# A change to a kernel

A Trainium2 kernel in raw Bass. Each change is traced through the code before it is run; then its result is given, and at the end why.

## The inputs

From the reference program:

~~~python
D_MODEL = 1024
BATCH = 1
SEQ = 1024
DEPTH = 1
DEC_BATCH = 8
DEC_SEQ = 4
PAST_LEN = 2048
PAGE_SIZE = 128
D_MIX = D_MODEL
D_SSM = D_MIX // 2
D_DIFF = D_MIX - D_SSM
P_SSM = 64
H_SSM = D_SSM // P_SSM
N_STATE = 128
SSM_GROUPS = 2
HEADS_PER_GROUP = H_SSM // SSM_GROUPS
CONV_W = 4
CONV_DIM = D_SSM + 2 * SSM_GROUPS * N_STATE
SSD_CHUNK = 128
DH_DIFF = 64
H_DIFF = D_DIFF // (2 * DH_DIFF)
Q_BLOCK = 128
N_BUCKETS = 32
REL_MAX_DIST = 128
N_KEYS = 128
N_EXPERTS = N_KEYS * N_KEYS
PEER_HEADS = 8
PEER_TOPK = 16
D_KEY = 256
PEER_BLOCK = 128
PLE_DIM = 256
IN_COLS = D_SSM + CONV_DIM + H_SSM + 3 * D_DIFF
SPLIT_AT = (D_SSM, D_SSM + CONV_DIM, D_SSM + CONV_DIM + H_SSM,
            D_SSM + CONV_DIM + H_SSM + D_DIFF, D_SSM + CONV_DIM + H_SSM + 2 * D_DIFF)
NEG_INF = -1e30
RMS_EPS = 1e-6
kernel_name = 'hybrid_ssd_diffattn_peer_step'
~~~

The reference program's inputs, by name, type and shape:

~~~text
x_prompt: float32 [1, 1024, 1024]
x_sample: float32 [8, 4, 1024]
cache_k: float32 [1, 160, 128, 4, 2, 64]
cache_v: float32 [1, 160, 128, 4, 128]
state_ssm: float32 [1, 8, 8, 64, 128]
state_conv: float32 [1, 8, 3, 1024]
page_table: int32 [8, 16]
p_prompt: float32 [1, 1, 1024, 256]
p_sample: float32 [1, 8, 4, 256]
g_mix: float32 [1, 1024]
w_in: float32 [1, 1024, 3080]
conv_w: float32 [1, 4, 1024]
conv_b: float32 [1, 1024]
dt_bias: float32 [1, 8]
a_log: float32 [1, 8]
d_skip: float32 [1, 8]
g_ssm_norm: float32 [1, 512]
lam_q1: float32 [1, 64]
lam_k1: float32 [1, 64]
lam_q2: float32 [1, 64]
lam_k2: float32 [1, 64]
g_diff_norm: float32 [1, 128]
rel_bias: float32 [32, 4]
w_out: float32 [1, 1024, 1024]
g_ffn: float32 [1, 1024]
w_query: float32 [1, 1024, 2048]
sub_keys: float32 [1, 2, 128, 128]
expert_u: float32 [1, 16384, 1024]
expert_v: float32 [1, 16384, 1024]
w_ple: float32 [1, 256, 1024]
w_ple_gate: float32 [1, 1024, 1024]
g_ple: float32 [1, 1024]
g_final: float32 [1024]
~~~

## The kernel

This version passes the check below. Parts that the changes do not touch are left out, as marked.

~~~python
# ... lines 1 to 3 stand in the diff
from concourse import mybir
F32 = mybir.dt.float32
I32 = mybir.dt.int32
U32 = mybir.dt.uint32
ALU = mybir.AluOpType
ACT = mybir.ActivationFunctionType
AX_X = mybir.AxisListType.X
ds = bass.ds
P = 128
D = 1024
KT = D // P
SEQ = 1024
PT = SEQ // P
NT = PT + 1
DEC_B, DEC_S = 8, 4
DEC = DEC_B * DEC_S
REP = P // DEC
D_SSM = 512
HS, PS, NS = 8, 64, 128
G = 2
CONV_W = 4
CONV_DIM = 1024
HD, DH = 4, 64
DV = 512
IN_COLS = 3080
C_Z, C_X, C_DT, C_Q, C_K, C_V = 0, 512, 1536, 1544, 2056, 2568
PAGES, PAGE = 16, 128
PAST = PAGES * PAGE
NEG = -1e30
EPS = 1e-6
LAM_INIT = 0.8 - 0.6 * math.exp(0.0)
X_OFF = PAST + DEC_S - 1
LINE = 3200
FAN = 2 * SEQ - 1
FAN_AT = X_OFF - (SEQ - 1)
KEYS = 128
PH, TOPK = 8, 16
SLOTS = PH * TOPK
PLE = 256
class Stage:
    def __init__(self, nc, ctx, tag):
        self.nc, self.ctx, self.tag, self.sems, self.pool_sems = nc, ctx, tag, {}, []
    def sb(self, name, shape, dt=F32):
        return self.ctx.enter_context(self.nc.sbuf_tensor(f"{self.tag}_{name}", shape, dt))
    def ps(self, name, shape, dt=F32):
        return self.ctx.enter_context(self.nc.psum_tensor(f"{self.tag}_{name}", shape, dt))
    def sem(self, name):
        s = self.ctx.enter_context(self.nc.semaphore(f"{self.tag}_{name}"))
        self.sems[name] = s
        return s
    def pool_sem(self, name):
        s = self.sem(name)
        self.pool_sems.append(s)
        return s
    def end_pass(self):
        nums = [s.num for s in self.sems.values()]
        if self.pool_sems:
            own = [s.num for s in self.pool_sems]
            self.nc.gpsimd.dma_reset(range(min(own), max(own) + 1))
        self.nc.multi_engine_barrier(list(self.nc.engines), sems_to_clear=range(min(nums), max(nums) + 1))
class Tally:
    def __init__(self, eng, sem):
        self.eng, self.sem, self.n = eng, sem, 0
    def did(self, ins):
        self.n += 1
        ins.then_inc(self.sem, 1)
        return self.n
    def settle(self):
        self.eng.wait_ge(self.sem, self.n)
    def step(self, ins):
        self.did(ins)
        self.settle()
        return self.n
def rows_of(vec, n=P):
    return vec.rearrange("(a n) -> a n", a=1).to_broadcast([n, vec.shape[0]])
def spread(vec, n=P):
    flat = vec.flatten()
    return bass.AP(flat.tensor, flat.offset, [[0, n], [1, flat.shape[-1]]])
def wide(ap, shape):
    return ap.unsqueeze(len(ap.shape)).to_broadcast(shape)
class Tables:
# ... lines 85 to 103 left out
    def vector(self, dve):
# ... lines 105 to 112 left out
        for n, (a, w) in enumerate(self.chunks):
            dve.wait_ge(self.line_mm, n + 1)
            v.did(dve.tensor_tensor(self.below[:, a:a + w], self.ps[n % 2][0:HD, 0:w], self.below[:, a:a + w], ALU.add))
    def tensor(self, pe):
        pe.wait_ge(self.v_done, 4)
        for n, (a, w) in enumerate(self.chunks):
# ... lines 119 to 124 left out
def project(nc, t, early):
    with ExitStack() as ctx:
# ... lines 127 to 129 left out
        st = Stage(nc, ctx, "pj")
        w = st.sb("w", [P, KT, IN_COLS])
        g = st.sb("g", [P, D])
        ident = st.sb("ident", [P, P])
        x = st.sb("x", [P, D])
        sq = st.sb("sq", [P, D])
        a = st.sb("a", [P, D])
# ... lines 137 to 157 left out
        def norm_act(act):
# ... lines 159 to 161 left out
            root(act, rs[:], ssq[:], D, eps[:]).then_inc(rooted, 1)
# ... lines 163 to 173 left out
        def take(act, dve=None):
            eng, half = (act, 0) if dve is None else (dve, 1)
            eng.wait_ge(turned, 1)
# ... lines 177 to 180 left out
        with ExitStack() as brief:
            tables = Tables(nc, brief, t, bank[0:2])
            with nc.Block() as block:
# ... lines 184 to 190 left out
                def _(act):
# ... lines 192 to 194 left out
                    for n, (_, c0, cols, _) in enumerate(plan):
# ... lines 196 to 217 left out
        with nc.Fori(0, NT) as i:
            with nc.Block() as block:
                @block.sync
                def _(sp):
                    sp.dma_start(x[:], t["x_all"][ds((i + 1) * P, P), :]).then_inc(x_in, 16)
                    row = ds(i * P, P)
                    sp.wait_ge(out_a, 1)
                    sp.dma_start(t["k_all"][row, :], o_k[:]).then_inc(stored, 16)
                    sp.wait_ge(out_v, 1)
                    sp.dma_start(t["v_all"][row, :], o_v[:]).then_inc(stored, 16)
                    sp.wait_ge(out_a, 2)
                    sp.dma_start(t["qT"][row, :], o_q[:]).then_inc(stored, 16)
                    sp.wait_ge(k_taken, 1)
                    sp.dma_start(t["kT"][row, :], o_kT[:]).then_inc(stored, 16)
                    sp.wait_ge(out_v, 2)
                    sp.dma_start(t["z"][row, :], o_z[:]).then_inc(stored, 16)
# ... lines 234 to 237 left out
                    sp.dma_start(t["dt"][row, :], o_dt[:]).then_inc(stored, 16)
# ... lines 239 to 262 left out
                def _(pe):
                    for n, (name, c0, cols, _) in enumerate(plan):
# ... lines 265 to 293 left out
def ssd(nc, t, sample):
    R, NB = (DEC, DEC_B) if sample else (P, 1)
    HALF = NS * 2
    with ExitStack() as ctx:
        st = Stage(nc, ctx, "ss" if sample else "sp")
# ... lines 299 to 353 left out
        def load(sp, row, i, beside=False):
# ... lines 355 to 365 left out
            sp.dma_start(dt_raw[:], t["dt"][row, :]).then_inc(z_in, 16)
            if beside:
                sp.wait_ge(gate_ready, 1)
            sp.dma_start(z[:], t["z"][row, :]).then_inc(z_in, 16)
# ... lines 370 to 412 left out
        class Inner:
            def __init__(self, beside):
                self.beside = beside
            def after(self, eng, sem, n):
                if self.beside:
                    eng.wait_ge(sem, n)
# ... lines 419 to 516 left out
        class Outer:
            @staticmethod
            def sync(sp, row):
# ... lines 520 to 527 left out
                else:
                    sp.dma_start(t["mix"][row, 0:D_SSM], y[:]).then_inc(stored, 16)
# ... lines 530 to 607 left out
        def outer_block(row):
            with nc.Block() as block:
                @block.sync
                def _(sp):
                    Outer.sync(sp, row)
# ... lines 613 to 681 left out
class Early:
# ... lines 683 to 686 left out
        st = Stage(self.stage.nc, ctx, "eb")
# ... lines 688 to 690 left out
    def fetch(self, eng, t, first, count):
        n_pool = t["cache_v"].shape[0]
        for j in range(count):
            page = eng.value_load(self.pages[0:1, ds(first + j, 1)], min_val=0, max_val=n_pool - 1)
            for dst, src, sem in ((self.kT, t["cache_kT"], self.k_in), (self.val, t["cache_v"], self.v_in)):
                eng.dma_start(dst[:, ds(first + j, 1), :].rearrange("p a n -> p (a n)"),
                              src[ds(page, 1), :, :].rearrange("a p n -> p (a n)")).then_inc(sem, 16)
def attend_prompt(nc, t, early):
    with ExitStack() as ctx:
        lasting = Stage(nc, ctx, "apl")
        rest_in = lasting.sem("rest_in")
        st = Stage(nc, ctx, "ap")
# ... lines 703 to 736 left out
        def load_head(eng, h, sem):
            cols = slice(h * P, (h + 1) * P)
            for dst, src in ((kT, t["kT"]), (qT, t["qT"])):
                eng.dma_start(dst[:, h, :].rearrange("p (j k) -> p j k", k=P),
                              src[0:SEQ, cols].rearrange("(j p) k -> p j k", p=P)).then_inc(sem, 16)
            eng.dma_start(bias[:, h, :], bass.AP(t["fan"].tensor, h * P * FAN + SEQ - 1 - (PT - 1) * P,
                                                 [[FAN - 1, P], [1, SEQ]])).then_inc(sem, 16)
            eng.dma_start(val[:, :, cols], t["v_all"][0:SEQ, cols].rearrange("(j p) e -> p j e", p=P)).then_inc(sem, 16)
# ... lines 745 to 937 left out
def attend_sample(nc, t, early):
    NR, NW = 2 * HD * DEC_S, HD * DEC_S
    NKEY = PAST + DEC_S
    with ExitStack() as ctx:
        st = Stage(nc, ctx, "as")
# ... lines 943 to 984 left out
        def new_keys(eng, b, slot):
            kt = t["kT"][SEQ:SEQ + P, :].rearrange("p (h q) -> p h q", h=HD)
            eng.dma_start(kN[slot][:], kt[:, :, ds(b * DEC_S, DEC_S)]).then_inc(k_in[slot], 16)
        def new_values(eng, b, slot, sem):
            eng.dma_start(vN[slot][:], t["v_all"][ds(SEQ + b * DEC_S, DEC_S), :]).then_inc(sem, 16)
        def fetch_keys(eng, b, slot):
            for p in range(PAGES):
                page = eng.value_load(pages[0:1, ds(b * PAGES + p, 1)], min_val=0, max_val=N_POOL - 1)
                eng.dma_start(kT[slot][:, p, :], k_pool[ds(page, 1), :, :].rearrange("a p n -> p (a n)")).then_inc(
                    k_in[slot], 16)
            new_keys(eng, b, slot)
        def fetch_values(eng, b, slot):
            for p in range(PAGES):
                page = eng.value_load(pages[0:1, ds(b * PAGES + p, 1)], min_val=0, max_val=N_POOL - 1)
                eng.dma_start(val[slot][:, p, :], v_pool[ds(page, 1), :, :].rearrange("a p n -> p (a n)")).then_inc(
                    v_in[slot], 16)
            new_values(eng, b, slot, v_in[slot])
# ... lines 1002 to 1099 left out
                                pe.wait_ge(k_in[0], FETCHED)
                                pe.wait_ge(maxed, 2)
                            make_scores(pe, 1 - j)
                        if j:
                            pe.wait_ge(mix_ready, 1)
                            pe.wait_ge(w_taken, 2)
                        for p in range(PAGES):
                            pe.matmul(p_w[:, p, :], s[j][:, p * PAGE:(p + 1) * PAGE], mix[j][:], start=True, stop=True)
                        pe.matmul(p_w[0:DEC_S, PAGES, :], s[j][:, PAST:], mix[j][:], start=True, stop=True).then_inc(
                            weighed, 1)
                        pe.wait_ge(w_taken, 2 * j + 2)
                        if j:
                            pe.wait_ge(v_in[1], FETCHED)
                            pe.wait_ge(o_taken, 1)
                        for p in range(PAGES):
                            pe.matmul(p_o[:], wT[:, p, :], val[j][:, p, :], start=(p == 0), stop=False)
                        pe.matmul(p_o[:], wT[0:DEC_S, PAGES, :], vN[j][:], start=False, stop=True).then_inc(mixed, 1)
                @block.vector
                def _(dve):
                    v = Tally(dve, v_done)
                    for j in range(ahead):
                        queries(dve, 2 * i + 1 + j, 1 - j)
                    for j in range(2):
                        if j < ahead:
                            if j:
                                dve.wait_ge(weighed, 1)
                            soften(dve, v, 1 - j, j)
                        dve.wait_ge(weighed, j + 1)
                        if j:
                            dve.wait_ge(mixed, 1)
                        dve.tensor_copy(wT[:, 0:PAGES, :], p_w[:, 0:PAGES, :]).then_inc(w_taken, 1)
                        dve.tensor_copy(wT[0:DEC_S, PAGES, :], p_w[0:DEC_S, PAGES, :]).then_inc(w_taken, 1)
                        dve.wait_ge(mixed, j + 1)
                        dve.tensor_copy(o_all[:, ds(2 * i + j, 1), :].rearrange("p a e -> p (a e)"), p_o[:]).then_inc(o_taken, 1)
                @block.scalar
                def _(act):
                    for j in range(ahead):
                        grow(act, 1 - j, j)
                @block.gpsimd
                def _(pool):
                    fetch_values(pool, 2 * i + 1, 1)
                    if not last:
                        pool.wait_ge(mixed, 1)
                        fetch_values(pool, 2 * i + 2, 0)
                        pool.wait_ge(v_in[0], FETCHED)
            st.end_pass()
        with nc.Fori(0, DEC_B // 2 - 1) as i:
            two_sequences(i, False)
        two_sequences(DEC_B // 2 - 1, True)
        with nc.Block() as block:
            @block.scalar
            def _(act):
                act.wait_ge(first, 16)
                for h in range(HD):
                    if h:
                        act.wait_ge(squared, h)
                    act.activation(sq[:], o[:, h, :], ACT.Square, accum_out=ssq[:, h:h + 1]).then_inc(squared, 1)
                act.wait_ge(squared, HD)
                root(act, rs[:], ssq[:], 2 * DH, eps[:DEC]).then_inc(rooted, 1)
            @block.vector
            def _(dve):
                v = Tally(dve, v_done)
                dve.wait_ge(first, 16)
                dve.wait_ge(rooted, 1)
                v.step(dve.reciprocal(rs[:], rs[:]))
                for h in range(HD):
                    dve.scalar_tensor_tensor(out=o[:, h, :], in0=o[:, h, :], scalar=rs[:, h:h + 1], in1=gd[:],
                                             op0=ALU.mult, op1=ALU.mult).then_inc(o_done, 1)
            @block.sync
            def _(sp):
                flat = o[:].rearrange("p h e -> p (h e)")
                for h in range(HD):
                    cols = slice(h * P, (h + 1) * P)
                    sp.dma_start(t["mix"][SEQ:SEQ + DEC, D_SSM + h * P:D_SSM + (h + 1) * P].rearrange(
                        "(b s) e -> s b e", s=DEC_S), o_all[h * DEC_S:(h + 1) * DEC_S, :, cols]).then_inc(consts, 16)
                sp.wait_ge(consts, 16 * HD)
                sp.dma_start(flat, t["mix"][SEQ:SEQ + DEC, D_SSM:]).then_inc(first, 16)
                sp.wait_ge(o_done, HD)
                for r in range(REP):
                    sp.dma_start(t["mix"][SEQ + r * DEC:SEQ + (r + 1) * DEC, D_SSM:], flat).then_inc(stored, 16)
# ... lines 1180 to 1190 stand in the diff
        wq = st.sb("wq", [P, KT, 2 * PH * KEYS])
        keysT = st.sb("keysT", [P, 2, KEYS])
        ident = st.sb("ident", [P, P])
        fold = st.sb("fold", [P, DEC])
        g = st.sb("g", [P, D])
# ... lines 1196 to 1202 stand in the diff
        dots = st.sb("dots", [P, SLOTS])
        act_out = st.sb("act_out", [P, SLOTS])
        coef = st.sb("coef", [P, SLOTS])
        diag = st.sb("diag", [P, DIAGS, P])
        h1_cur = st.sb("h1_cur", [P, D])
        h1 = st.sb("h1", [P, D])
        m = st.sb("m", [P, D])
        aT = st.sb("aT", [P, KT, P])
        ssq, rs = (st.sb(n, [P, 1]) for n in ("ssq", "rs"))
        qT = [st.sb(f"qT{k}", [P, 4, P]) for k in range(2)]
        s = st.sb("s", [P, 4, KEYS])
        s_less = st.sb("s_less", [P, 4, KEYS])
        top = st.sb("top", [P, 4, TOPK])
        top_i = st.sb("top_i", [P, 4, TOPK], U32)
        top_f = st.sb("top_f", [P, 4, TOPK])
        cand = st.sb("cand", [P, 2, TOPK, TOPK])
        cand_less = st.sb("cand_less", [P, 2, TOPK * TOPK])
        best = st.sb("best", [P, 2, TOPK])
        pos = st.sb("pos", [P, 2 * TOPK], U32)
        side_i = st.sb("side_i", [P, 2, 2 * TOPK], U32)
        side = st.sb("side", [P, 2, 2 * TOPK])
        hot = st.sb("hot", [P, 2, 2 * TOPK, TOPK])
        pick = st.sb("pick", [P, 2, 2 * TOPK])
        idx_f = st.sb("idx_f", [P, 2 * TOPK])
        neg = st.sb("neg", [P, 2])
        total = st.sb("total", [P, 2])
        idx_next = st.sb("idx_next", [P, SLOTS], I32)
        gate_next = st.sb("gate_next", [P, SLOTS])
        acc = [st.ps(f"acc{k}", [P, 512]) for k in range(2)]
        pt = [st.ps(f"pt{k}", [P, 512]) for k in range(2)]
        pq = [st.ps(f"pq{k}", [P, 4, P]) for k in range(2)]
        pk = [st.ps(f"pk{k}", [P, 4, KEYS]) for k in range(2)]
        consts, wo_in, v_done, idx_ready, copied, stored = (
            st.sem(n) for n in ("consts", "wo_in", "v_done", "idx_ready", "copied", "stored"))
        wq_in = [st.sem(f"wq_in{n}") for n in range(4)]
        u_used, v_used, gelu_done, coef_ready, diag_ready, folded, h2_ready = (
            st.sem(n) for n in ("u_used", "v_used", "gelu_done", "coef_ready", "diag_ready", "folded", "h2_ready"))
        (x_in, f_turned, f_taken_a, f_taken_v, projected, h1_ready, squared, rooted, m_ready, q_made, q_taken, s_made,
         s_taken, ranked, grown) = (
            st.sem(n) for n in (
                "x_in", "f_turned", "f_taken_a", "f_taken_v", "projected", "h1_ready", "squared", "rooted", "m_ready",
                "q_made", "q_taken", "s_made", "s_taken", "ranked", "grown"))
        came = [st.pool_sem(f"came{k}") for k in range(RING)]
        def pause(steps):
            return (None for _ in range(steps))
        class Front:
            def __init__(self, row):
                self.row = row
            def sync(self, sp):
                sp.dma_start(m[:], t["mix"][self.row, :]).then_inc(x_in, 16)
                sp.dma_start(h1[:], t["x_all"][self.row, :]).then_inc(x_in, 16)
            @staticmethod
            def tensor(pe, first=False):
                def turn():
                    for k in range(KT):
                        mm = pe.transpose(pt[k // 4][:, (k % 4) * P:(k % 4 + 1) * P], m[:, k * P:(k + 1) * P], ident[:])
                    mm.then_inc(f_turned, 1)
                pe.wait_ge(x_in, 32)
                turn()
                yield from pause(4)
                pe.wait_ge(f_taken_a, 1)
                pe.wait_ge(f_taken_v, 1)
                if first:
                    pe.wait_ge(wo_in, 16 * KT)
                for n in range(2):
                    for k in range(KT):
                        mm = pe.matmul(pt[n][:], aT[:, k, :], wo[:, k, n * 512:(n + 1) * 512],
                                       start=(k == 0), stop=(k == KT - 1))
                        if k % 2:
                            if k == KT - 1:
                                mm.then_inc(projected, 1)
                            yield
                yield from pause(7)
                pe.wait_ge(m_ready, 1)
                turn()
                yield from pause(4)
                pe.wait_ge(f_taken_a, 2)
                pe.wait_ge(f_taken_v, 2)
                behind = 0 if first else 1
                for n in range(4 + behind):
# ... lines 1283 to 1306 left out
            def scalar(act):
# ... lines 1308 to 1321 left out
                root(act, rs[:], ssq[:], D, eps[:]).then_inc(rooted, 1)
# ... lines 1323 to 1336 left out
            def vector(dve, v):
# ... lines 1338 to 1359 left out
                                         op1=ALU.mult).then_inc(m_ready, 1)
                yield from pause(4)
                take(2)
                yield from pause(12)
                for n in range(4):
                    dve.wait_ge(s_made, n + 1)
                    dve.tensor_copy(s[:], pk[n % 2][:]).then_inc(s_taken, 1)
                    dve.wait_ge(s_taken, n + 1)
                    for j in range(4):
                        v.did(dve.max(top[:, j, 0:8], s[:, j, :]))
                    yield
                    v.settle()
                    for j in range(4):
                        v.did(dve.match_replace(s_less[:, j, :], top[:, j, 0:8], s[:, j, :], NEG))
                    yield
                    v.settle()
                    for j in range(4):
                        v.did(dve.max(top[:, j, 8:16], s_less[:, j, :]))
                    yield
                    for j in range(4):
                        v.did(dve.max_index(top_i[:, j, 0:8], top[:, j, 0:8], s[:, j, :]))
                    yield
                    v.settle()
                    for j in range(4):
                        v.did(dve.max_index(top_i[:, j, 8:16], top[:, j, 8:16], s_less[:, j, :]))
                    yield
                    for h in range(2):
                        v.did(dve.tensor_tensor(cand[:, h], wide(top[:, 2 * h, :], [P, TOPK, TOPK]),
                                                top[:, 2 * h + 1:2 * h + 2, :].to_broadcast([P, TOPK, TOPK]), ALU.add))
                    yield
                    v.settle()
                    v.did(dve.tensor_copy(top_f[:], top_i[:]))
                    if n:
                        divide(n - 1)
                    flat = [cand[:, h].rearrange("p a b -> p (a b)") for h in range(2)]
                    for h in range(2):
                        v.did(dve.max(best[:, h, 0:8], flat[h]))
                    yield
                    v.settle()
                    for h in range(2):
                        v.did(dve.match_replace(cand_less[:, h, :], best[:, h, 0:8], flat[h], NEG))
                    v.did(dve.tensor_scalar(neg[:], best[:, :, 0], -1.0, None, ALU.mult))
                    yield
                    v.settle()
                    v.did(dve.max(best[:, 0, 8:16], cand_less[:, 0, :]))
                    dve.max(best[:, 1, 8:16], cand_less[:, 1, :]).then_inc(ranked, 1)
                    yield
                    v.settle()
                    dve.wait_ge(ranked, n + 1)
                    for h in range(2):
                        v.did(dve.max_index(pos[:, h * TOPK:h * TOPK + 8], best[:, h, 0:8], flat[h]))
                        v.did(dve.max_index(pos[:, h * TOPK + 8:(h + 1) * TOPK], best[:, h, 8:16], cand_less[:, h, :]))
                    yield
                    v.settle()
                    v.did(dve.tensor_scalar(side_i[:, 0, :], pos[:], 4, None, ALU.logical_shift_right))
                    v.did(dve.tensor_scalar(side_i[:, 1, :], pos[:], TOPK - 1, None, ALU.bitwise_and))
                    v.settle()
                    v.step(dve.tensor_copy(side[:], side_i[:]))
                    for c in range(2):
                        v.did(dve.tensor_tensor(hot[:, c], wide(side[:, c, :], [P, 2 * TOPK, TOPK]),
                                                iota[:].unsqueeze(1).to_broadcast([P, 2 * TOPK, TOPK]), ALU.is_equal))
                    yield
                    v.settle()
                    for c in range(2):
                        for h in range(2):
                            part = hot[:, c, h * TOPK:(h + 1) * TOPK, :]
                            v.did(dve.tensor_tensor(part, part,
                                                    top_f[:, 2 * h + c:2 * h + c + 1, :].to_broadcast([P, TOPK, TOPK]),
                                                    ALU.mult))
                    yield
                    v.settle()
                    v.step(dve.tensor_reduce(pick[:], hot[:], AX_X, ALU.add))
                    yield
                    v.step(dve.scalar_tensor_tensor(out=idx_f[:], in0=pick[:, 0, :], scalar=float(KEYS), in1=pick[:, 1, :],
                                                    op0=ALU.mult, op1=ALU.add))
                    c0 = 2 * n * TOPK
                    v.did(dve.tensor_copy(idx_next[:, c0:c0 + 2 * TOPK], idx_f[:]))
                    yield
                yield from pause(5)
                divide(3)
# ... lines 1440 to 1448 stand in the diff
                        rows, cols = slice(r * DEC, (r + 1) * DEC), slice(2 * r * TOPK, 2 * (r + 1) * TOPK)
                        dve.tensor_copy(idx_cur[rows, 0:2 * TOPK], idx_next[rows, cols]).then_inc(idx_ready, 1)
                        v.did(dve.tensor_copy(gate_cur[rows, 0:2 * TOPK], gate_next[rows, cols]))
                else:
                    dve.tensor_copy(idx_cur[:], idx_next[:]).then_inc(idx_ready, REP)
                    v.did(dve.tensor_copy(gate_cur[:], gate_next[:]))
                dve.tensor_copy(m_cur[:], m[:]).then_inc(copied, 1)
                v.settle()
            def close(self, dve):
                yield
                for n in range(2):
                    part = slice(n * 512, (n + 1) * 512)
                    dve.tensor_tensor(h1_cur[:, part], h1_cur[:, part], acc[n][:], ALU.add).then_inc(h2_ready, 1)
                    yield
                yield from pause(3)
                dve.wait_ge(stored, 16)
                dve.tensor_copy(h1_cur[:], h1[:]).then_inc(copied, 1)
# ... lines 1466 to 1491 stand in the diff
                    if (i - COEF_LAG) % GRP == 0 and 0 <= q < self.slots // GRP:
                        cols = slice(q * GRP, (q + 1) * GRP)
# ... lines 1494 to 1501 stand in the diff
                    if i >= LAG:
                        slot = i - LAG
                        if slot % GRP == 0:
                            act.wait_ge(coef_ready, slot // GRP + 1)
                        if slot >= DIAGS:
                            act.wait_ge(v_used, slot - DIAGS + 1)
                        act.activation(diag[:, slot % DIAGS, :], ident[:], ACT.Copy,
                                       scale=coef[:, slot:slot + 1]).then_inc(diag_ready, 1)
                        next(front, None)
                    if i < self.slots and i % GRP == GRP - 1:
                        cols = slice(i + 1 - GRP, i + 1)
                        act.wait_ge(u_used, i + 1)
                        act.activation(act_out[:, cols], dots[:, cols], ACT.Gelu).then_inc(gelu_done, 1)
                for _ in front:
                    pass
# ... lines 1517 to 1528 stand in the diff
                for _ in front:
                    pass
        front = Front(slice(0, P))
        with nc.Block() as block:
            @block.sync
            def _(sp):
                front.sync(sp)
                sp.wait_ge(consts, 16 * 5)
            @block.gpsimd
            def _(pool):
                pool.iota(iota_i[:], pattern=[[1, TOPK]], base=0, channel_multiplier=0).then_inc(copied, 1)
            @block.scalar
            def _(act):
                act.dma_start(ident[:], t["ident"]).then_inc(consts, 16)
                act.dma_start(g[:], spread(t["g_ffn"])).then_inc(consts, 16)
                act.dma_start(fold[:], t["fold"]).then_inc(consts, 16)
                act.dma_start(keysT[:, 0, :], t["keysT"][:, 0, :]).then_inc(consts, 16)
                act.dma_start(keysT[:, 1, :], t["keysT"][:, 1, :]).then_inc(consts, 16)
                for k in range(KT):
                    act.dma_start(wo[:, k, :], t["w_out"][k * P:(k + 1) * P, :]).then_inc(wo_in, 16)
                for n in range(4):
                    cols = slice(n * 4 * KEYS, (n + 1) * 4 * KEYS)
                    act.dma_start(wq[:, :, cols], t["w_query"].rearrange("(k p) n -> p k n", p=P)[:, :, cols]).then_inc(
                        wq_in[n], 16)
                for _ in front.scalar(act):
                    pass
            @block.vector
            def _(dve):
                v = Tally(dve, v_done)
                v.did(dve.memset(eps[:], EPS))
                v.did(dve.memset(h1_cur[:], 0.0))
                dve.wait_ge(copied, 1)
                v.step(dve.tensor_copy(iota[:], iota_i[:]))
                dve.wait_ge(consts, 16 * 5)
                for _ in front.vector(dve, v):
                    pass
            @block.tensor
            def _(pe):
                pe.wait_ge(consts, 16 * 5)
                for _ in front.tensor(pe, first=True):
                    pass
                for n in range(2):
                    pe.matmul(acc[n][:], ident[:], m[:, n * 512:(n + 1) * 512], start=True, stop=True)
        st.end_pass()
        gather = Gather(SLOTS)
        with nc.Fori(0, NT - 1) as k:
            front = Front(ds((k + 1) * P, P))
            with nc.Block() as block:
                @block.sync
                def _(sp):
                    gather.sync(sp, ds(k * P, P))
                    sp.wait_ge(copied, 2)
                    front.sync(sp)
                    sp.wait_ge(stored, 16)
                @block.gpsimd
                def _(pool):
                    gather.pool(pool)
                @block.scalar
                def _(act):
                    gather.scalar(act, front.scalar(act))
                @block.vector
                def _(dve):
                    v = Tally(dve, v_done)
                    gather.start(dve, v, False)
                    gather.vector(dve, front.vector(dve, v))
                @block.tensor
                def _(pe):
                    gather.tensor(pe, front.tensor(pe))
            st.end_pass()
        last = Gather(2 * TOPK)
        with nc.Block() as block:
            @block.sync
            def _(sp):
                last.sync(sp, slice(SEQ, SEQ + P))
                sp.wait_ge(h2_ready, 4)
                for r in range(2 * REP):
                    at = SEQ + P + r * DEC
                    sp.dma_start(t["h2"][at:at + DEC, :], h1_cur[0:DEC, :]).then_inc(stored, 16)
                sp.wait_ge(stored, 16 * (1 + 2 * REP))
            @block.gpsimd
# ... lines 1609 to 1614 left out
            def _(dve):
# ... lines 1616 to 1618 left out
                dve.wait_ge(v_used, 2 * TOPK)
                for n in range(2):
                    part = slice(n * 512, (n + 1) * 512)
                    dve.tensor_copy(h1[:, part], acc[n][:]).then_inc(h1_ready, 1)
# ... lines 1623 to 1635 left out
def finish(nc, t):
    with ExitStack() as ctx:
# ... lines 1638 to 1640 left out
        st = Stage(nc, ctx, "fi")
        wg = st.sb("wg", [P, KT, D])
        wp = st.sb("wp", [P, PLE // P, D])
        g1 = st.sb("g1", [P, D])
        g2 = st.sb("g2", [P, D])
        ident = st.sb("ident", [P, P])
        eps = st.sb("eps", [P, 1])
        x = st.sb("x", [P, D])
        h = st.sb("h", [P, D])
        a = st.sb("a", [P, D])
# ... lines 1651 to 1653 left out
        sig = st.sb("sig", [P, D])
        sq, sq2 = (st.sb(n, [P, D]) for n in ("sq", "sq2"))
        h3 = st.sb("h3", [P, D])
        y = st.sb("y", [P, D])
# ... lines 1658 to 1665 left out
        def norm_act(act):
# ... lines 1667 to 1669 left out
            root(act, rs[:], ssq[:], D, eps[:]).then_inc(rooted, 1)
# ... lines 1671 to 1688 left out
        with nc.Block() as block:
            @block.sync
            def _(sp):
                sp.dma_start(x[:], t["h2"][P:2 * P, :]).then_inc(x_in, 16)
                sp.dma_start(g1[:], spread(t["g_ple"])).then_inc(consts, 16)
                sp.dma_start(g2[:], spread(t["g_final"])).then_inc(consts, 16)
                sp.dma_start(ident[:], t["ident"]).then_inc(consts, 16)
                w_gate = t["w_ple_gate"].rearrange("(k p) n -> p k n", p=P)
                for n in range(2):
                    part = slice(n * 512, (n + 1) * 512)
                    sp.dma_start(wg[:, :, part], w_gate[:, :, part]).then_inc(gate_in[n], 16)
                    if n == 0:
                        sp.dma_start(wp[:], t["w_ple"].rearrange("(k p) n -> p k n", p=P)).then_inc(ple_in, 16)
# ... lines 1702 to 1718 left out
        def out_act(act):
            act.activation(sq2[:], h3[:], ACT.Square, accum_out=ssq2[:]).then_inc(squared2, 1)
            act.wait_ge(squared2, 1)
            root(act, rs2[:], ssq2[:], D, eps[:]).then_inc(rooted2, 1)
# ... lines 1723 to 1764 left out
                    v = Tally(dve, v_done)
                    out_dve(dve, v)
                    norm_dve(dve)
                    dve.wait_ge(y_ready, 1)
                    for n in range(2):
                        part = slice(n * 512, (n + 1) * 512)
                        dve.wait_ge(sig_ready, n + 1)
                        dve.wait_ge(added, n + 1)
                        v.step(dve.tensor_tensor(sig[:, part], sig[:, part], pp[n][:], ALU.mult))
                        dve.tensor_tensor(h3[:, part], h[:, part], sig[:, part], ALU.add).then_inc(h3_ready, 1)
                    dve.wait_ge(h3_ready, 2)
                    take_dve(dve)
            st.end_pass()
        with nc.Block() as block:
            @block.scalar
            def _(act):
                out_act(act)
            @block.vector
            def _(dve):
                out_dve(dve, Tally(dve, v_done))
            @block.sync
            def _(sp):
                sp.wait_ge(y_ready, 1)
                sp.dma_start(t["y"][NT * P:(NT + 1) * P, :], y[:]).then_inc(stored, 16)
                sp.wait_ge(stored, 16)
        st.end_pass()
        lasting.end_pass()
_SCRATCH = {
    "line": (HD, LINE), "fan": (HD, P, FAN), "qT": (NT * P, DV), "kT": (NT * P, DV), "z": (NT * P, D_SSM),
    "xbc": (CONV_W - 1 + NT * P, CONV_DIM), "xbc_s": (DEC_B, CONV_W - 1 + DEC_S, CONV_DIM), "dt": (NT * P, HS),
    "mix": (NT * P, D), "h2": ((NT + 2) * P, D),
}
_OUTPUTS = {
    "y": ((NT + 1) * P, D), "k_all": (NT * P, DV), "v_all": (NT * P, DV), "ssm_p": (NS, D_SSM),
    "ssm_s": (DEC_B, NS, D_SSM), "conv_p": (CONV_W - 1, CONV_DIM), "conv_s": (DEC_B, CONV_W - 1, CONV_DIM),
}
def program(nc, t):
    with ExitStack() as ctx:
        early = Early(nc, ctx)
        project(nc, t, early)
        ssd(nc, t, sample=False)
        ssd(nc, t, sample=True)
        with ExitStack() as both:
            early.hold(both)
            attend_prompt(nc, t, early)
            attend_sample(nc, t, early)
        early.stage.end_pass()
    experts(nc, t)
    finish(nc, t)
def _constants(np):
    f = np.float32
    low = [b if b <= 16 else math.ceil(16 * 8 ** ((b - 16) / 16)) for b in range(32)]
    seq = np.kron(np.eye(DEC_B, dtype=f), np.ones((DEC_S, DEC_S), f))
    own = np.kron(np.eye(DEC_B, dtype=f), np.ones((DEC_S, 1), f))
    pair = np.eye(HD * DEC_S, dtype=f)
    return {
        "edges": np.array(list(zip(low, low[1:] + [10 ** 9])), f),
        "ident": np.eye(P, dtype=f),
        "cum_p": np.triu(np.ones((P, P), f)), "cum_s": np.triu(seq), "same_s": seq,
        "own_s": own, "own_cols": np.ascontiguousarray(own.T),
        "sel_w": np.concatenate([pair, pair]),
        "sign_w": np.repeat(np.array([[1, 0], [0, -1]], f), HD * DEC_S, axis=0),
        "fold": np.tile(np.eye(DEC, dtype=f), (REP, 1)),
    }
def _layout(np, i):
    def tiled(prompt, sample, width):
        s = sample.reshape(DEC, width)
        return np.concatenate([prompt.reshape(SEQ, width)] + [s] * REP)
    x = tiled(i["x_prompt"], i["x_sample"], D)
    p = tiled(i["p_prompt"], i["p_sample"], PLE)
    n_pool = i["cache_k"].shape[1]
    pages = i["page_table"]
    out = {
        "x_all": np.concatenate([x, x[SEQ:]]),
        "pT": p.reshape(NT, P, PLE // P, P).transpose(0, 3, 2, 1).reshape(NT * P, PLE),
        "cache_kT": i["cache_k"].reshape(n_pool, PAGE, HD, 2 * DH).transpose(0, 3, 2, 1).reshape(n_pool, P, HD * PAGE),
        "cache_v": i["cache_v"].reshape(n_pool, PAGE, DV),
        "ssm_in": i["state_ssm"].reshape(DEC_B, D_SSM, NS).transpose(0, 2, 1),
        "state_conv": i["state_conv"][0],
        "pages": pages.reshape(1, -1),
# ... lines 1845 to 1853 stand in the diff
    import numpy as np
    import concourse.bacc as bacc
    from concourse.bass_utils import run_bass_kernel_spmd
    nc = bacc.Bacc("TRN2", target_bir_lowering=False, num_devices=1)
    data = {**_layout(np, {k: np.asarray(v) for k, v in inputs.items()}), **_constants(np)}
    arrays, t = {}, {}
    for name, a in data.items():
        a = np.ascontiguousarray(a)
        arrays[f"in_{name}"] = a
        t[name] = nc.dram_tensor(f"in_{name}", a.shape, mybir.dt.from_np(a.dtype), kind="ExternalInput").ap()
    for name, shape in _SCRATCH.items():
        t[name] = nc.dram_tensor(f"mid_{name}", shape, F32, kind="Internal").ap()
    for name, shape in _OUTPUTS.items():
        t[name] = nc.dram_tensor(f"out_{name}", shape, F32, kind="ExternalOutput").ap()
    program(nc, t)
    r = run_bass_kernel_spmd(nc, [arrays], core_ids=[0]).results[0]
    y, k, v = r["out_y"][P:], r["out_k_all"], r["out_v_all"]
    s = slice(SEQ, SEQ + DEC)
    ssm_p = r["out_ssm_p"].T.reshape(1, 1, HS, PS, NS)
    ssm_s = r["out_ssm_s"].transpose(0, 2, 1).reshape(1, DEC_B, HS, PS, NS)
    return (y[:SEQ].reshape(1, SEQ, D), y[s].reshape(DEC_B, DEC_S, D),
            k[:SEQ].reshape(1, 1, SEQ, HD, 2, DH), v[:SEQ].reshape(1, 1, SEQ, HD, 2 * DH),
            np.ascontiguousarray(ssm_p), r["out_conv_p"].reshape(1, 1, CONV_W - 1, CONV_DIM),
            k[s].reshape(1, DEC_B, DEC_S, HD, 2, DH), v[s].reshape(1, DEC_B, DEC_S, HD, 2 * DH),
            np.ascontiguousarray(ssm_s), r["out_conv_s"].reshape(1, DEC_B, CONV_W - 1, CONV_DIM))
~~~

## The check

Each version is built for the chip and then run in the instruction-level simulator with its race detector on. The run must end, and the outputs must be finite and agree with the reference within bounds. A version can fail by a data race, a semaphore race, a deadlock, NaN or inf, wrong values, a read of memory that it has not written, or a refusal by the build. The simulator fills memory that was never written with NaN and refuses most reads of bytes that still belong to an earlier tile.

## Change 1, to the kernel above

~~~diff
--- before.py
+++ after.py
@@ -1,3 +1,4 @@
+import itertools
 import math
 from contextlib import ExitStack
 import concourse.bass as bass
@@ -1180,11 +1181,11 @@
                 sp.wait_ge(stored, 16 * REP)
         st.end_pass()
 def experts(nc, t):
-    RING = 15
+    RING = 7
     DIAGS = 8
-    GRP = 4
+    GRP = 2
     COEF_LAG = GRP + 1
-    LAG = GRP + 3
+    LAG = GRP + 2
     with ExitStack() as ctx:
         st = Stage(nc, ctx, "ex")
         wo = st.sb("wo", [P, KT, D])
@@ -1196,7 +1197,7 @@
         eps = st.sb("eps", [P, 1])
         iota_i = st.sb("iota_i", [P, TOPK], I32)
         iota = st.sb("iota", [P, TOPK])
-        ring = st.sb("ring", [P, RING, D])
+        ring = st.sb("ring", [P, RING, 2 * D])
         m_cur = st.sb("m_cur", [P, D])
         idx_cur = st.sb("idx_cur", [P, SLOTS], I32)
         gate_cur = st.sb("gate_cur", [P, SLOTS])
@@ -1440,9 +1441,6 @@
         class Gather:
             def __init__(self, slots):
                 self.slots, self.steps = slots, range(slots + LAG)
-                self.order = [it for i in self.steps
-                              for it in [("u", i)] * (i < slots) + [("v", i - LAG)] * (i >= LAG)]
-                self.at = {it: n for n, it in enumerate(self.order)}
             def start(self, dve, v, sample):
                 if sample:
                     for r in range(REP):
@@ -1466,26 +1464,23 @@
             def sync(self, sp, row):
                 sp.wait_ge(h2_ready, 2)
                 sp.dma_start(t["h2"][row, :], h1_cur[:]).then_inc(stored, 16)
-            def landed(self, eng, it):
-                n = self.at[it]
-                eng.wait_ge(came[n % RING], 16 * (n // RING + 1))
+            def landed(self, eng, slot):
+                eng.wait_ge(came[slot % RING], 16 * (slot // RING + 1))
             def pool(self, pool):
                 pool.wait_ge(idx_ready, REP)
-                for n, (kind, slot) in enumerate(self.order):
-                    if n >= RING:
-                        k0, s0 = self.order[n - RING]
-                        pool.wait_ge(u_used if k0 == "u" else v_used, s0 + 1)
-                    table = t["expert_u"] if kind == "u" else t["expert_v"]
-                    pool.indirect_dma_start(ring[:, n % RING, :], None, table,
+                for slot in range(self.slots):
+                    if slot >= RING:
+                        pool.wait_ge(v_used, slot - RING + 1)
+                    pool.indirect_dma_start(ring[:, slot % RING, :], None, t["expert_uv"],
                                             bass.IndirectOffsetOnAxis(idx_cur[:, slot:slot + 1], 0)).then_inc(
-                        came[n % RING], 16)
+                        came[slot % RING], 16)
             def vector(self, dve, front=iter(())):
-                close = self.close(dve)
+                side = itertools.chain(self.close(dve), front)
                 dve.wait_ge(copied, 1)
                 for i in self.steps:
                     if i < self.slots:
-                        self.landed(dve, ("u", i))
-                        u = ring[:, self.at[("u", i)] % RING, :]
+                        self.landed(dve, i)
+                        u = ring[:, i % RING, 0:D]
                         dve.tensor_tensor_reduce(out=u, in0=u, in1=m_cur[:], scale=1.0, scalar=0.0, op0=ALU.mult,
                                                  op1=ALU.add, accum_out=dots[:, i:i + 1]).then_inc(u_used, 1)
                     q = (i - COEF_LAG) // GRP
@@ -1494,8 +1489,8 @@
                         dve.wait_ge(gelu_done, q + 1)
                         dve.tensor_tensor(coef[:, cols], act_out[:, cols], gate_cur[:, cols], ALU.mult).then_inc(
                             coef_ready, 1)
-                    next(close if i < LAG else front, None)
-                for _ in front:
+                    next(side, None)
+                for _ in side:
                     pass
             def scalar(self, act, front=iter(())):
                 for i in self.steps:
@@ -1517,12 +1512,12 @@
             def tensor(self, pe, front=iter(())):
                 for slot in range(self.slots):
                     pe.wait_ge(diag_ready, slot + 1)
-                    self.landed(pe, ("v", slot))
+                    self.landed(pe, slot)
                     if slot == 0:
                         pe.wait_ge(h2_ready, 2)
-                    row = self.at[("v", slot)] % RING
                     for n in range(2):
-                        mm = pe.matmul(acc[n][:], diag[:, slot % DIAGS, :], ring[:, row, n * 512:(n + 1) * 512],
+                        mm = pe.matmul(acc[n][:], diag[:, slot % DIAGS, :],
+                                       ring[:, slot % RING, D + n * 512:D + (n + 1) * 512],
                                        start=(slot == 0), stop=(slot == self.slots - 1))
                     mm.then_inc(v_used, 1)
                     next(front, None)
@@ -1845,9 +1840,10 @@
         "keysT": i["sub_keys"][0].transpose(2, 0, 1),
         "lam": np.stack([i[n][0] for n in ("lam_q1", "lam_k1", "lam_q2", "lam_k2")]),
         "rel_bias": i["rel_bias"], "g_final": i["g_final"],
+        "expert_uv": np.concatenate([i["expert_u"][0], i["expert_v"][0]], axis=1),
     }
     for n in ("g_mix", "w_in", "conv_w", "conv_b", "dt_bias", "a_log", "d_skip", "g_ssm_norm", "g_diff_norm", "w_out",
-              "g_ffn", "w_query", "expert_u", "expert_v", "w_ple", "w_ple_gate", "g_ple"):
+              "g_ffn", "w_query", "w_ple", "w_ple_gate", "g_ple"):
         out[n] = i[n][0]
     return out
 def kernel(**inputs):
~~~

### Trace

1. Diff, in order.
- `import itertools` is added.
- `RING` goes 15→7, `GRP` 4→2, `COEF_LAG` 5→3, `LAG` 7→4.
- `ring` goes from `[P, 15, D]` to `[P, 7, 2 * D]`.
- `order` and `at` are removed.
- `landed` and `pool` are indexed by slot. One gather fetches a u row and a v row from `expert_uv`, and reuse waits only on `v_used`.
- `vector` chains `close` and `front`, and reads `ring[:, i % RING, 0:D]`.
- `tensor` reads columns D to 2D of the slot.
- `_layout` adds `expert_uv` and drops the two separate tables.

2. Space and names. The old ring takes 15·1024·4 = 61440 bytes per partition and the new one 7·2048·4 = 57344, so the stage shrinks. `expert_uv` is a concatenation on axis 1 of two `[16384, 1024]` tables, so a row is u then v, 2048 floats. The host loop turns every entry of `_layout` into an ExternalInput, so `t["expert_uv"]` exists. The destination `ring[:, slot % RING, :]` is 128 rows of 2048 floats, matching one table row per index. The gather stays on GpSimd, where the Trainium skill (DMA: Bandwidth & Descriptors) places indirect DMAs. No cast is involved. The local name `side` in `Gather.vector` does not touch the tile `side`, which belongs to another function's closure.

3. Does any reuse of a ring slot race with DVE, now that `u_used` is not waited on by the pool? DVE writes `0:D` of slot s in place and increments `u_used`. For slot 0: the Gelu of columns 0:2 waits `u_used` 2; coef waits `gelu_done` 1; `diag` waits `coef_ready` 1; PE waits `diag_ready` 1; `v_used` becomes 1; the pool issues slot 7. For slot 64: Gelu group 32 waits `u_used` 66, and the same chain leads to `v_used` 65, which slot 71 waits for (71-7+1 = 65). For slot 127 there is no successor; slot 127 itself waits `v_used` 121. DVE's access is therefore ordered transitively by semaphores. PE reads D to 2D while DVE writes 0 to D, so those are disjoint bytes.

4. Can two gathers share one `came` semaphore in flight? Slot s+7 is issued after `v_used` s+1, and PE waited `16 * (s // 7 + 1)` before that matmul. Slot 0 needs 16, slot 7 needs 32, slot 127 needs 16·19 = 304 on `came[1]`. The full count is always waited on before the next gather, so the page's warning about intermediate counts is met. DVE's wait for s precedes `u_used`, hence also the next gather.

5. Group arithmetic. Coef runs at i = 3, 5, ..., q = (i-3)/2. For 128 slots q = 63 falls at i = 129, and the steps end at 131. For 32 slots q = 15 falls at i = 33, and they end at 35. Scalar Gelu for group q is at step 2q+1. Diag slot 0 is at step 4 and waits `coef_ready` 1, produced at DVE step 3. Diag slot 127 is at step 131 and waits 64. The division is even in both.

6. Is seven slots deep enough? DVE step i needs `v_used` i-6. For i = 7 that is 1, needing diag 0, coef 0 from step 3 and Gelu 0 from scalar step 1. For i = 70 it is 64: diag slot 63 at scalar step 67, coef group 31 at DVE step 65. Earlier Gelus up to step 65 need `u_used` 66, given by DVE steps up to 65. `diag` reuse waits `v_used` slot-7, which is earlier still. The bare pipeline does not close a cycle.

7. What does `close` do now? Its calls: 1 reaches the first yield; 2 and 3 add acc[0] and acc[1] with `h2_ready`; 4 to 6 are pauses; 7 waits `stored` 16, copies `h1` and increments `copied`. The seventh call is at i = 6. The old `i < LAG` with LAG 4 would have cut it short; the chain carries it through and enters `front` in the same call. PE slot 0 waits `h2_ready` 2, raised at i = 2, before it overwrites acc. `sp` stores `h1_cur` between `h2_ready` 2 and `stored` 16, so the later copy into `h1_cur` is ordered.

8. Does the first front part deadlock? After slot 0 PE enters `front` and waits `x_in` 32, which needs `copied` 2, which needs DVE step 6. Steps 0 to 6 use slots 0 to 6, none with a `v_used` wait. Step 5 needs `gelu_done` 2, from scalar step 3, before the scalar front starts at step 4. If the scalar front blocks there on `f_turned`, the next coef it starves is step 7. DVE thus completes step 6's close, `sp` loads, and PE turns. The fit holds.

9. Later front parts. DVE call c is now at step c+5, scalar call l at step l+3, PE call p after slot p-1. PE blocked at call p lets DVE reach step p+6, so c ≤ p+1 (the old ring gave about p+7). PE waits `f_taken_v` 1 at its fifth call, and `m_ready` at its twentieth, so those DVE parts must fall by calls 6 and 21. A scalar front blocked at call l leaves DVE at least step l+4, so c ≤ l-1, where the old constants gave two calls more. DVE waiting in call c can count on PE calls up to at least c+3.

10. Which waits decide this? DVE after `m_ready` has four pauses, `take(2)`, twelve pauses, then 14 yields for each of four groups. PE turns at call 20 and waits `f_taken_v` 2 at call 24; with `m_ready` by call 20, `take(2)` comes by call 24, inside 25. The scalar body, the start of the vector front and PE's score loop are among the lines left out, so their pauses cannot be counted. The printed pauses put consumers after producers: four after each turn and seven after `projected`.

11. Front length. DVE has 132-6 = 126 calls, and any remainder is drained by `for _ in side`; PE and scalar drain too. In the last block `front` is empty, `close` still ends at i = 6 of 36, and `v_used` reaches 32 as waited. `h1` is rewritten by DVE only after that.

12. Weighing. No operand, count or byte fault appears. The riskiest new access is the gather into slot s+7 over DVE's in-place u half, closed by `pool.wait_ge(v_used, slot - RING + 1)` through the coef and diag chain. The remaining risk is a deadlock from the narrower slack between the fronts and the ring, whose deciding pauses are partly unprinted. The forecast is a pass.

Verdict before the run: it passes the check (chance of passing: 77 in 100).

### Result

The version passed the check. It also gave the right result on a Trainium2 chip.

## Why change 1 passed

A near version deadlocked:

~~~text
DeadlockException: Deadlock detected!
simulate(): machine quiescent with 42 timeline(s) still parked — deadlock:
  core 0 I-5213: parked on SemWait { wait: SyncWait { sync_type: semaphore, id: 254, ant_name: Some("ex_v_used"), wait_mode: sem_ge_imm, wait_value: Some(2), wait_reg: None }, receive_overhead_ns: 8 }
  core 0 I-5705: parked on SemWait { wait: SyncWait { sync_type: semaphore, id: 125, ant_name: Some("ex_f_turned"), wait_mode: sem_ge_imm, wait_value: Some(1), wait_reg: None }, receive_overhead_ns: 8 }
[cut]
~~~

From that version to this one:

~~~diff
--- before.py
+++ after.py
@@ -1,2 +1,3 @@
+import itertools
 import math
 from contextlib import ExitStack
@@ -1475,5 +1476,5 @@
                         came[slot % RING], 16)
             def vector(self, dve, front=iter(())):
-                close = self.close(dve)
+                side = itertools.chain(self.close(dve), front)
                 dve.wait_ge(copied, 1)
                 for i in self.steps:
@@ -1489,6 +1490,6 @@
                         dve.tensor_tensor(coef[:, cols], act_out[:, cols], gate_cur[:, cols], ALU.mult).then_inc(
                             coef_ready, 1)
-                    next(close if i < LAG else front, None)
-                for _ in front:
+                    next(side, None)
+                for _ in side:
                     pass
             def scalar(self, act, front=iter(())):
~~~

The easiest place to break was the hand-over from `close` to `front` once `LAG` fell to 4. `close` needs seven calls: three for the first yield and the two acc additions, three pauses, then the call that runs `dve.tensor_copy(h1_cur[:], h1[:]).then_inc(copied, 1)`. The near version's `next(close if i < LAG else front, None)` gives it four calls, at i = 0 to 3, and never returns to it.

`copied` then stays at 1, and sync stops at `sp.wait_ge(copied, 2)` before `front.sync(sp)`. Nothing raises `x_in`, so PE parks after slot 0 at `pe.wait_ge(x_in, 32)` and `v_used` stays at 1.

The message fits. The wait on `ex_v_used` for 2 is likely the pool's gather of slot 8 (8 - 7 + 1 = 2), and `ex_f_turned` for 1 waits for the turn that PE has not reached. The message does not name the engines.

`side = itertools.chain(self.close(dve), front)` runs `close` to its end at i = 6 whatever `LAG` is. That step is reachable: slots 0 to 6 need no `v_used` wait, and the coef at step 5 needs `gelu_done` 2 from scalar step 3, before the scalar front starts. The deciding rule comes from the code: a generator's increment exists only if the generator is advanced that far.

The trace in hindsight. The forecast was right. Step 7 decided it by counting seven calls of `close` and seeing that "the old `i < LAG` with LAG 4 would have cut it short"; step 8 closed the first front wait.

Step 5 is false at "Diag slot 127 is at step 131 and waits 64". The wait on `coef_ready` stands under `if slot % GRP == 0`, so slot 126, at step 130, waits for 64 and slot 127 has no such wait; the order is the same.

Step 9 is one call short at "the old ring gave about p+7". There u_i waits for `v_used` i-14, so DVE reaches step p+14, which is call p+8.

Steps 9 and 10 rested in part on left-out front lines. The pass settles their doubt about deadlock for this version. Step 12 named the in-place u half as the riskiest access, while the near run shows that the hand-over was the sharper risk.

To carry over. When a pipeline's lag constant shrinks and the same constant decides how many times a generator is advanced, count the calls the generator needs before its last increment, and check that the new constant or a chain still delivers them.
